# A change to a kernel

A Trainium2 kernel in raw Bass. Each change is traced through the code before it is run; then its result is given, and at the end why.

## The inputs

From the reference program:

~~~python
D_MODEL = 1024
BATCH = 1
SEQ = 1024
DEPTH = 1
HEAD_DIM = 64
CONV_WIDTH = D_MODEL // 2
CONV_K = 3
N_Q_HEADS = (D_MODEL // 2) // HEAD_DIM
N_KV_HEADS = 2
Q_PER_KV = N_Q_HEADS // N_KV_HEADS
ATTN_WIDTH = N_Q_HEADS * HEAD_DIM
KV_WIDTH = N_KV_HEADS * HEAD_DIM
MIX_WIDTH = CONV_WIDTH + ATTN_WIDTH
IN_WIDTH = 3 * CONV_WIDTH + ATTN_WIDTH + 2 * KV_WIDTH
WINDOW = 128
BLOCK = 128
N_BUCKETS = 32
MAX_DISTANCE = 128
N_EXPERTS = 32
TOP_K = 4
D_FF = D_MODEL
SWIGLU_LIMIT = 7.0
SWIGLU_ALPHA = 1.702
MOE_BLOCK = 128
EPS = 1e-5
kernel_name = "hymba_conv_swa_sink_t5_moe_block"
_drawn_inputs = setup_inputs
def setup_inputs(seed: int = 0) -> dict:
    key = jax.random.key(seed)
    ks = jax.random.split(key, 20)
    f32 = jnp.float32
    nrm = lambda k, shape, s: jax.random.normal(k, shape, f32) * s
    return {
        "x": nrm(ks[0], (BATCH, SEQ, D_MODEL), 1.0),
        "norm_mix": 1.0 + nrm(ks[1], (DEPTH, D_MODEL), 0.02),
        "w_in": nrm(ks[2], (DEPTH, D_MODEL, IN_WIDTH), D_MODEL ** -0.5),
        "b_in": nrm(ks[3], (DEPTH, IN_WIDTH), 0.02),
        "conv_w": nrm(ks[4], (DEPTH, CONV_K, CONV_WIDTH), CONV_K ** -0.5),
        "q_norm": 1.0 + nrm(ks[5], (DEPTH, HEAD_DIM), 0.02),
        "k_norm": 1.0 + nrm(ks[6], (DEPTH, HEAD_DIM), 0.02),
        "sinks": nrm(ks[7], (DEPTH, N_Q_HEADS), 1.0),
        "rel_bias": nrm(ks[8], (N_BUCKETS, N_Q_HEADS), 0.1),
        "out_norm_conv": 1.0 + nrm(ks[9], (DEPTH, CONV_WIDTH), 0.02),
        "out_norm_attn": 1.0 + nrm(ks[10], (DEPTH, ATTN_WIDTH), 0.02),
        "w_out": nrm(ks[11], (DEPTH, MIX_WIDTH, D_MODEL), MIX_WIDTH ** -0.5),
        "b_out": nrm(ks[12], (DEPTH, D_MODEL), 0.02),
        "norm_ffn": 1.0 + nrm(ks[13], (DEPTH, D_MODEL), 0.02),
        "w_router": nrm(ks[14], (DEPTH, D_MODEL, N_EXPERTS), D_MODEL ** -0.5),
        "b_router": nrm(ks[15], (DEPTH, N_EXPERTS), 0.01),
        "w1": nrm(ks[16], (DEPTH, N_EXPERTS, D_MODEL, 2 * D_FF), D_MODEL ** -0.5),
        "b1": nrm(ks[17], (DEPTH, N_EXPERTS, 2 * D_FF), 0.02),
        "w2": nrm(ks[18], (DEPTH, N_EXPERTS, D_FF, D_MODEL), D_FF ** -0.5),
        "b2": nrm(ks[19], (DEPTH, N_EXPERTS, D_MODEL), 0.02),
    }
def setup_inputs(seed=0):
    import zlib
    import numpy as np
    out = dict(_drawn_inputs(seed))
    spreads = {}
    factors = {'sinks': 5.325, 'b1': 6.852, 'b2': 7.921}
    for name, (base, spread) in spreads.items():
        noise = np.random.default_rng([zlib.crc32(name.encode()), seed]).standard_normal(out[name].shape)
        drawn = base * np.exp(spread * noise) if base else spread * noise
        out[name] = __import__('jax').numpy.asarray(drawn.astype(out[name].dtype))
    for name, factor in factors.items():
        out[name] = (out[name] * factor).astype(out[name].dtype)
    return out
~~~

## The kernel

This version passes the check below. Parts that the changes do not touch are left out, as marked.

~~~python
from contextlib import ExitStack
import numpy as np
import concourse.bass as bass
from concourse import mybir
ALU = mybir.AluOpType
ACT = mybir.ActivationFunctionType
F32 = mybir.dt.float32
BF16 = mybir.dt.bfloat16
I32 = mybir.dt.int32
U32 = mybir.dt.uint32
AX_X = mybir.AxisListType.X
P = 128
D = 1024
S = 1024
NB = S // P
KD = D // P
CW = 512
CC = CW // P
HD = 64
NH = 8
HALF = NH // 2
NKV = 2
AW = NH * HD
KVW = NKV * HD
QKV0 = 3 * CW
IN_W = 3 * CW + AW + 2 * KVW
NBUCKET = 32
MAX_DISTANCE = 128
NE = 32
TOP_K = 4
LIMIT = 7.0
ALPHA = 1.702
EPS = 1e-5
MASKED = -1e30
CAP = 256
SIZE_STEP = 8
SIZES = tuple(range(P, 209, SIZE_STEP)) + (CAP,)
PIECES = 12
P1 = 8
LOADS = PIECES // 2
PW = 256
REL_W = 384
C_ID, C_TRI, C_IOTA, C_ONES, C_E, C_PART, C_TOK, C_HOT = 0, 128, 256, 512, 640, 672, 673, 689
C_MASK = C_HOT + REL_W
C_FLIP = C_MASK + REL_W
C_W = C_FLIP + P
def constants():
    c = np.zeros((P, C_W), np.float32)
    p = np.arange(P)
    c[:, C_ID:C_ID + P] = np.eye(P)
    c[:, C_TRI:C_TRI + P] = p[:, None] < p[None, :]
    c[:, C_IOTA:C_IOTA + CAP] = np.arange(CAP)
    c[:, C_ONES:C_ONES + P] = 1.0
    c[:, C_E:C_E + NE] = np.arange(NE)
    c[:, C_PART] = p
    tok = p[:, None] + P * np.arange(NB)[None, :]
    c[:, C_TOK:C_TOK + NB] = tok // 32
    c[:, C_TOK + NB:C_TOK + 2 * NB] = tok % 32
    half = NBUCKET // 2
    rel = 255 - np.arange(REL_W)
    n = np.maximum(rel, 1).astype(np.float32)
    large = half + (np.log(n / half) / np.log(MAX_DISTANCE / half) * (NBUCKET - half)).astype(np.int32)
# ... lines 63 to 68 left out
    def __init__(self, sem, unit=1, credit=0):
        self.sem, self.unit, self.credit = sem, unit, credit
    def of(self, t):
        n = t + (1 + self.credit)
        return n if self.unit == 1 else n * self.unit
class Steps:
    def __init__(self, sem, per):
        self.sem, self.per, self.n = sem, per, 0
    def did(self, ins):
        ins.then_inc(self.sem, 1)
        self.n += 1
    def value(self, t):
        return t * self.per + self.n
# ... lines 82 to 85 left out
def head_of(s):
    return HALF * (s // HALF) + 2 * (s % 2) + s % HALF // 2
def mixer(nc, x_rows, out_rows, h2_rows, rel_rows, norm_mix, w_in, b_in, conv_w, q_norm, k_norm, sinks,
          rel_bias, out_norm_conv, out_norm_attn, w_out, b_out, norm_ffn, w_router, b_router, const,
          cst, picked, gates, before):
    ident = cst[:, C_ID:C_ID + P]
    with ExitStack() as ctx:
        def sb(name, shape, dt=F32):
            return ctx.enter_context(nc.sbuf_tensor(name, shape, dt))
        def ps(name, shape):
            return ctx.enter_context(nc.psum_tensor(name, shape, F32))
        all_sems = []
        def sem(name):
            all_sems.append(ctx.enter_context(nc.semaphore(name)))
            return all_sems[-1]
        credited = []
        def event(name, unit=1, credit=0):
            e = Event(sem(name), unit, credit)
            if credit:
                credited.append(e)
            return e
# ... lines 107 to 162 left out
        def cols(n):
            used[0] += n
            return small[:, used[0] - n:used[0]]
# ... lines 166 to 202 left out
        x_turned = [event("x_turned_a"), event("x_turned_b")]
# ... lines 204 to 281 left out
        def wait(eng, e, t):
            eng.wait_ge(e.sem, e.of(t))
        @block.sync
        def _(sp):
            w_rows = w_in[0].rearrange("(k p) n -> p k n", p=P)
            sp.dma_start(x_in[:], x_rows[0:P, :]).then_inc(x_loaded.sem, 16)
            for dst, src in early:
                sp.dma_start(dst, src).then_inc(early_loaded, 16)
            for i in range(2):
                part = slice(i * KD // 2, (i + 1) * KD // 2)
                sp.dma_start(w_in_sb[:, part, QKV0:IN_W], w_rows[:, part, QKV0:IN_W]).then_inc(qkv_w_loaded[i], 16)
            sp.dma_start(b_qkv_row[:], b_in[0, QKV0:IN_W].partition_broadcast(P)).then_inc(qkv_b_loaded, 16)
            sp.wait_ge(rel_made, 1)
            sp.dma_start(rel_rows, rel_row).then_inc(rel_stored, 16)
            def load_conv_w(c):
                for j in range(3):
                    first = j * CW + c * P
                    sp.dma_start(w_in_sb[:, :, first:first + P], w_rows[:, :, first:first + P]).then_inc(conv_w_loaded[c], 16)
            load_conv_w(0)
            sp.wait_ge(rel_stored, 16)
            slanted = bass.AP(tensor=rel_rows.tensor, offset=0, ap=[[1, P], [REL_W, NH], [1, 2 * P]])
            sp.dma_start(probs[:], slanted).then_inc(bias_loaded, 16)
            for c in range(1, CC):
                load_conv_w(c)
            for dst, src in late:
                sp.dma_start(dst, src).then_inc(late_loaded, 16)
            sp.dma_start(w_out_sb[:], w_out[0].rearrange("(k p) n -> p k n", p=P)).then_inc(out_w_loaded, 16)
            def load_block(n, rows):
                wait(sp, x_normed, n)
                sp.dma_start(x_in[:], rows).then_inc(x_loaded.sem, 16)
            def load_residual(t):
                wait(sp, x1_ready, t - 1)
                sp.dma_start(x_res[:], x_rows[bass.ds(t * P, P), :]).then_inc(res_loaded.sem, 16)
            with sp.Fori(0, NB - 1) as t:
                load_block(t, x_rows[bass.ds((t + 1) * P, P), :])
                load_residual(t)
            load_residual(NB - 1)
# ... lines 319 to 440 left out
            def mean(ss, ms, width):
                return nc.vector.tensor_scalar(ms, ss, 1.0 / width, EPS, ALU.mult, ALU.add)
# ... lines 443 to 496 left out
            def then_wait(t, ins):
                vstep.did(ins)
                dve.wait_ge(vstep.sem, vstep.value(t))
# ... lines 500 to 632 left out
            def turn_x(n, i):
                for k in range(4 * i, 4 * i + 4):
                    last = pe.transpose(ps_c[:, i, (k % 4) * P:(k % 4 + 1) * P], xn[:, k * P:(k + 1) * P], ident)
                last.then_inc(x_turned[i].sem, 1)
# ... lines 637 to 766 left out
                one_block(t, True)
            one_block(NB - 1, False)
def experts(nc, h2_rows, out_rows, w1, b1, w2, b2, cst, picked, gates, before):
    ident = cst[:, C_ID:C_ID + P]
    ones = cst[:, C_ONES:C_ONES + P]
    last_size = len(SIZES) - 1
    second_rows = ((SIZES.index(144), 16), (SIZES.index(192), 64), (last_size, P))
    with ExitStack() as ctx:
        def sb(name, shape, dt=F32):
            return ctx.enter_context(nc.sbuf_tensor(name, shape, dt))
        def ps(name, shape):
            return ctx.enter_context(nc.psum_tensor(name, shape, F32))
        def sem(name):
            return ctx.enter_context(nc.semaphore(name))
        credited = []
        def event(name, unit=1, credit=0):
            e = Event(sem(name), unit, credit)
            if credit:
                credited.append(e)
            return e
        def wait(eng, e, t):
            eng.wait_ge(e.sem, e.of(t))
        w_slot = sb("w_slot", [P, LOADS, KD, 2 * PW])
        b1T = sb("b1T", [P, 2 * P1, NE])
        b2T = sb("b2T", [P, KD, NE])
        b1_cur = sb("b1_cur", [P, 2 * P1])
        b2_cur = sb("b2_cur", [P, KD])
        place = sb("place", [P, NB, NE])
        gate_parts = sb("gate_parts", [P, NB, 3, NE], BF16)
        base_row = sb("base_row", [P, P])
        job_row = sb("job_row", [1, 2 * P], I32)
        jobs = sb("jobs", [1, 2], I32)
        iota_b = sb("iota_b", [P, CAP], BF16)
        place_cur = sb("place_cur", [P, NB])
        token = sb("token", [P, NB])
        match = sb("match", [P, NB, CAP], BF16)
        entry = sb("entry", [P, NB, 5], BF16)
        list_sb = sb("list_sb", [P, 2, 5])
        gate_next = sb("gate_next", [P, 2])
        idx_next = sb("idx_next", [P, 2], I32)
        gate_cur = sb("gate_cur", [P, 2])
        idx_cur = sb("idx_cur", [P, 2], I32)
        x_got = sb("x_got", [P, 2, D])
        xT = sb("xT", [P, KD, CAP])
        glu = sb("glu", [P, 3, CAP])
        lin = sb("lin", [P, 3, CAP])
        sig = sb("sig", [P, 3, CAP])
        act_T = sb("act_T", [P, P1, CAP])
        yT = sb("yT", [P, KD, CAP])
        b2_rows = yT[:].rearrange("p m n -> p (m n)")[:, 0:D]
        y_rows = sb("y_rows", [P, 2, D])
        carrier = sb("carrier", [P, 3])
        counts = sb("counts", [P, NE])
        rank = sb("rank", [P, NB, NE])
        other = sb("other", [P, NB, NE])
        n_jobs = sb("n_jobs", [P, NE])
        over = sb("over", [P, 2, NE])
        last_job = sb("last_job", [P, NE])
# ... lines 825 to 831 left out
        earlier = sb("earlier", [P, P])
        order = sb("order", [P, P])
        ends = sb("ends", [1, len(SIZES)], I32)
        narrow = sb("narrow", [P, 8])
        ps_unit = [ps(f"ps_unit{i}", [P, 2, CAP]) for i in range(3)]
        ps_list = ps("ps_list", [P, 512])
        ps_x = [ps(f"ps_x{i}", [P, 2, CAP]) for i in range(2)]
        ps_y = [ps(f"ps_y{i}", [P, 2, 2, P]) for i in range(2)]
        biases_turned = sem("biases_turned")
        biases_read = sem("biases_read")
        carrier_cleared = sem("carrier_cleared")
        buffers = sem("expert_buffers_cleared")
        counters_copied = sem("counters_copied")
        ranked = sem("ranked")
        fields_ready = sem("fields_ready")
        keys_spread = sem("keys_spread")
        order_ready = sem("order_ready")
        fields_spread = sem("fields_spread")
        table_ready = sem("table_ready")
        rstep = Steps(sem("routing_step"), 0)
        units_cleared = sem("units_cleared")
        place_taken = event("place_taken")
        entry_ready = event("entry_ready")
        matched = event("matched")
        gate_summed = event("gate_summed")
        listed = event("listed")
        list_read = event("list_read")
        idx_ready = event("idx_ready")
        gathered_a = event("gathered_a", 16)
        gathered_b = event("gathered_b", 16)
        x_turned = [event(f"x_rows_turned{i}") for i in range(4)]
        xT_ready = [event(f"xT_ready{i}") for i in range(4)]
        w_loaded = [event(f"w_loaded{i}", 16) for i in range(LOADS)]
        unit_done = [event(f"unit_done{p}", 1, 1) for p in range(PIECES)]
        unit_read = [event(f"unit_read{p}", 1, 1) for p in range(PIECES)]
        b1_ready = event("b1_ready")
        cur_ready = event("cur_ready")
        b2_ready = event("b2_ready")
        glu_ready = [event(f"glu_ready{p}") for p in range(P1)]
        sig_ready = [event(f"sig_ready{p}") for p in range(P1)]
        scaled = [event(f"scaled{p}") for p in range(P1)]
        act_ready = [event(f"act_ready{p}") for p in range(P1)]
        y_turned = [event(f"y_turned{i}") for i in range(4)]
        y_read = [event(f"y_read{i}", 1, 1) for i in range(4)]
        pool_moved = Event(sem("pool_moved"), 32, 1)
        carried = [event(f"carried{i}", 1, 1) for i in range(2)]
        TABLES = 4
        block = ctx.enter_context(nc.Block())
        def job_loop(eng):
            eng.wait_ge(table_ready, TABLES)
            n = eng.value_load(jobs[0:1, 0:1], min_val=1, max_val=NE + S * TOP_K // CAP)
            return eng.Fori(0, n)
        def expert_of(eng, q):
            return eng.value_load(job_row[0:1, bass.ds(q, 1)], min_val=0, max_val=NE - 1)
        def size_at(q):
            return job_row[0:1, bass.ds(q + P, 1)]
        def size_of(eng, q):
            return eng.value_load(size_at(q), min_val=0, max_val=last_size)
        @block.sync
        def _(sp):
            def load_pieces(i, e):
                w, first = (w1, 2 * i * PW) if 2 * i < P1 else (w2, (2 * i - P1) * PW)
                src = w[0, e, :, first:first + 2 * PW].rearrange("o (k p) f -> p (o k) f", p=P)
                sp.dma_start(w_slot[:, i, :, :], src).then_inc(w_loaded[i].sem, 16)
            sp.wait_ge(pool_moved.sem, 32)
            with job_loop(sp) as q:
                e = expert_of(sp, q)
                for i in range(LOADS):
                    wait(sp, unit_done[2 * i + 1], q - 1)
                    load_pieces(i, bass.ds(e, 1))
        @block.gpsimd
        def _(pool):
            pool.dma_start(y_rows[0:NE, :, :].rearrange("e h f -> e (h f)"), b1[0]).then_inc(pool_moved.sem, 16)
            pool.dma_start(b2_rows[0:NE, :], b2[0]).then_inc(pool_moved.sem, 16)
            for e in credited:
                pool.sem_inc(e.sem, e.unit * e.credit)
            nc.gpsimd.memset(carrier[:], 0.0).then_inc(carrier_cleared, 1)
            nc.gpsimd.memset(x_got[:], 0.0).then_inc(buffers, 1)
            pool.wait_ge(carrier_cleared, 1)
            def second_block(size, move):
                (small, a), (middle, b), (_, c) = second_rows
                with pool.If(size > small):
                    with pool.If(size > middle):
                        move(c)
                    with pool.Else():
                        move(b)
                with pool.Else():
                    move(a)
            def carry_wait(q, i):
                wait(pool, carried[i], q - 1)
                nc.gpsimd.tensor_tensor(carrier[:, i:i + 1], carrier[:, 2:3], carrier[:, 2:3],
                                        ALU.add).then_inc(carried[i].sem, 1)
            def get(done, i, n):
                nc.gpsimd.indirect_dma_start(
                    out=x_got[0:n, i, :], out_offset=None, in_=h2_rows,
                    in_offset=bass.IndirectOffsetOnAxis(ap=idx_next[0:n, i:i + 1], axis=0)).then_inc(done.sem, 16)
            def gather(t):
                get(gathered_a, 0, P)
                second_block(size_of(pool, t), lambda n: get(gathered_b, 1, n))
            def scatter(t):
                def put(i, n):
                    nc.gpsimd.indirect_dma_start(
                        out=out_rows, out_offset=bass.IndirectOffsetOnAxis(ap=idx_cur[0:n, i:i + 1], axis=0),
                        in_=y_rows[0:n, i, :], in_offset=None, compute_op=ALU.add).then_inc(pool_moved.sem, 16)
                put(0, P)
                second_block(size_of(pool, t), lambda n: put(1, n))
            pool.wait_ge(buffers, 1)
            wait(pool, idx_ready, 0)
            get(gathered_a, 0, P)
            get(gathered_b, 1, P)
            with job_loop(pool) as q:
                wait(pool, x_turned[3], q)
                wait(pool, idx_ready, q + 1)
                carry_wait(q, 0)
                gather(q + 1)
                wait(pool, pool_moved, q - 1)
                wait(pool, y_read[3], q)
                carry_wait(q, 1)
                scatter(q)
            pool.wait_ge(gathered_a.sem, 16)
            n = pool.value_load(jobs[0:1, 0:1], min_val=1, max_val=NE + S * TOP_K // CAP)
            wait(pool, pool_moved, n - 1)
        @block.scalar
        def _(act):
            nc.scalar.copy(iota_b[:], cst[:, C_IOTA:C_IOTA + CAP]).then_inc(counters_copied, 1)
            nc.scalar.copy(entry[:, :, 0], cst[:, C_TOK:C_TOK + NB]).then_inc(counters_copied, 1)
            nc.scalar.copy(entry[:, :, 1], cst[:, C_TOK + NB:C_TOK + 2 * NB]).then_inc(counters_copied, 1)
            for bank in (*(u[:].rearrange("p u n -> p (u n)") for u in ps_unit),
                         *(y[:].rearrange("p h u n -> p (h u n)") for y in ps_y)):
                nc.scalar.activation(bank, cst[:, 0:2 * CAP], ACT.Copy, scale=0.0).then_inc(units_cleared, 1)
            act.wait_ge(biases_read, 3)
            with job_loop(act) as q:
                e = expert_of(act, q)
                wait(act, unit_read[PIECES - 1], q - 1)
                nc.scalar.copy(b2_cur[:], b2T[:, :, bass.ds(e, 1)].rearrange("p m o -> p (m o)")).then_inc(b2_ready.sem, 1)
                for p in range(P1):
                    wait(act, glu_ready[p], q)
                    nc.scalar.activation(sig[:, p % 3, :], glu[:, p % 3, :], ACT.Sigmoid,
                                         scale=ALPHA).then_inc(sig_ready[p].sem, 1)
                wait(act, b2_ready, q)
                for p in range(P1, PIECES):
                    wait(act, unit_done[p], q)
                    for u in range(2):
                        m = 2 * (p - P1) + u
                        last = nc.scalar.activation(yT[:, m, :], ps_unit[p % 3][:, u, :], ACT.Identity,
                                                    bias=b2_cur[:, m:m + 1])
                    last.then_inc(unit_read[p].sem, 1)
        @block.vector
        def _(dve):
            v = nc.vector
            def then_wait(ins):
                rstep.did(ins)
                dve.wait_ge(rstep.sem, rstep.n)
            def match_tokens(t, e, base):
                v.tensor_scalar(place_cur[:], place[:, :, e].rearrange("p b o -> p (b o)"),
                                base, None, ALU.subtract).then_inc(place_taken.sem, 1)
                v.tensor_copy(entry[:, :, 2:5], gate_parts[:, :, :, e].rearrange("p b g o -> p b (g o)"))
                wait(dve, place_taken, t)
                for b in range(NB):
                    last = v.tensor_scalar(match[:, b, :], iota_b[:], place_cur[:, b:b + 1], None, ALU.is_equal)
                last.then_inc(matched.sem, 1)
            def read_list(t):
                wait(dve, listed, t)
                lists = ps_list[:, 0:10].rearrange("p (h f) -> p h f", h=2)
                v.tensor_copy(list_sb[:], lists).then_inc(list_read.sem, 1)
                wait(dve, list_read, t)
                v.scalar_tensor_tensor(out=idx_next[:], in0=list_sb[:, :, 0], scalar=32.0, in1=list_sb[:, :, 1],
                                       op0=ALU.mult, op1=ALU.add).then_inc(idx_ready.sem, 1)
                v.tensor_reduce(gate_next[:], list_sb[:, :, 2:5], AX_X, ALU.add).then_inc(gate_summed.sem, 1)
# ... lines 1001 to 1033 left out
            assert SIZES[:-1] == tuple(SIZES[0] + SIZE_STEP * i for i in range(last_size))
            then_wait(v.tensor_scalar(limits[:, 0, :], cst[:, C_IOTA:C_IOTA + last_size], float(SIZE_STEP), float(SIZES[0]),
                                      ALU.mult, ALU.add))
            then_wait(v.tensor_scalar(limits[:, 1, :], limits[:, 0, :], narrow[:, 4:5], None, ALU.is_lt))
            then_wait(v.tensor_reduce(fields[:, 1:2], limits[:, 1, :], AX_X, ALU.add))
            v.tensor_scalar(narrow[:, 5:6], narrow[:, 0:1], NE - 0.5, 4096.0, ALU.is_gt, ALU.mult)
            then_wait(v.scalar_tensor_tensor(out=narrow[:, 6:7], in0=fields[:, 1:2], scalar=-float(P), in1=job,
                                             op0=ALU.mult, op1=ALU.add))
            then_wait(v.tensor_tensor(order_key[:], narrow[:, 5:6], narrow[:, 6:7], ALU.add))
            then_wait(v.tensor_scalar(reached[:, 0, :], cst[:, C_IOTA:C_IOTA + len(SIZES)], float(P),
                                      float(P * (1 - last_size)), ALU.mult, ALU.add))
            v.tensor_scalar(reached[:, 1, :], reached[:, 0, :], order_key[:], None, ALU.is_gt).then_inc(fields_ready, 1)
            dve.wait_ge(keys_spread, 1)
            then_wait(v.tensor_scalar(earlier[:], ps_list[:, 2 * P:3 * P], order_key[:], None, ALU.is_lt))
            then_wait(v.tensor_reduce(order_rank[:], earlier[:], AX_X, ALU.add))
            v.tensor_copy(ends[:], ps_list[0:1, 3 * P:3 * P + len(SIZES)]).then_inc(table_ready, 1)
            v.tensor_scalar(order[:], cst[:, C_IOTA:C_IOTA + P], order_rank[:], None, ALU.is_equal).then_inc(order_ready, 1)
            dve.wait_ge(fields_spread, 1)
            v.tensor_copy(jobs[0:1, 0:1], last_job[0:1, NE - 1:NE]).then_inc(table_ready, 1)
            v.tensor_copy(job_row[:], ps_list[0:1, P:3 * P]).then_inc(table_ready, 1)
            v.tensor_copy(base_row[:], ps_list[:, 3 * P:4 * P]).then_inc(table_ready, 1)
            dve.wait_ge(table_ready, TABLES)
            match_tokens(0, bass.ds(expert_of(dve, 0), 1), base_row[:, 0:1])
            def read_xT(t, i):
                wait(dve, x_turned[i], t)
                v.tensor_copy(xT[:, 2 * i:2 * i + 2, :], ps_x[i % 2][:]).then_inc(xT_ready[i].sem, 1)
            def clip(q, p):
                wait(dve, unit_done[p], q)
                v.tensor_scalar(glu[:, p % 3, :], ps_unit[p % 3][:, 0, :], b1_cur[:, 2 * p:2 * p + 1], LIMIT,
                                ALU.add, ALU.min).then_inc(glu_ready[p].sem, 1)
                v.tensor_scalar(lin[:, p % 3, :], ps_unit[p % 3][:, 1, :], b1_cur[:, 2 * p + 1:2 * p + 2], LIMIT + 1.0,
                                ALU.add, ALU.min).then_inc(unit_read[p].sem, 1)
            def finish(q, p):
                wait(dve, sig_ready[p], q)
                v.tensor_tensor(sig[:, p % 3, :], sig[:, p % 3, :], glu[:, p % 3, :], ALU.mult).then_inc(scaled[p].sem, 1)
                wait(dve, scaled[p], q)
                v.scalar_tensor_tensor(out=act_T[:, p, :], in0=lin[:, p % 3, :], scalar=1.0 - LIMIT, in1=sig[:, p % 3, :],
                                       op0=ALU.max, op1=ALU.mult).then_inc(act_ready[p].sem, 1)
            def read_y(q, i):
                wait(dve, y_turned[i], q)
                for h in range(2):
                    last = v.tensor_scalar(y_rows[:, h, i * PW:(i + 1) * PW],
                                           ps_y[i % 2][:, h, :, :].rearrange("p u c -> p (u c)"),
                                           gate_cur[:, h:h + 1], None, ALU.mult)
                last.then_inc(y_read[i].sem, 1)
            dve.wait_ge(biases_turned, 1)
            turned = ps_x[0][:].rearrange("p a b -> p (a b)").rearrange("p (j u e) -> p j u e", u=2, e=NE)
            b1_units = b1T[:].rearrange("p (j u) e -> p j u e", u=2)
            v.tensor_copy(b1_units[:, :, 0, :], turned[:, :, 0, :]).then_inc(biases_read, 1)
            v.tensor_scalar(b1_units[:, :, 1, :], turned[:, :, 1, :], 1.0, None, ALU.add).then_inc(biases_read, 1)
            v.tensor_copy(b2T[:], ps_x[1][:].rearrange("p a b -> p (a b)")[:, 0:KD * NE].rearrange(
                "p (m e) -> p m e", e=NE)).then_inc(biases_read, 1)
            read_list(0)
            for i in range(4):
                read_xT(0, i)
            dve.wait_ge(biases_read, 3)
            with job_loop(dve) as q:
                e = expert_of(dve, q)
                e_next = expert_of(dve, q + 1)
                v.tensor_copy(b1_cur[:], b1T[:, :, bass.ds(e, 1)].rearrange("p m o -> p (m o)")).then_inc(b1_ready.sem, 1)
                wait(dve, b1_ready, q)
                for p in range(P1):
                    if p >= 1:
# ... lines 1097 to 1100 left out
                    if p == 3:
                        wait(dve, gate_summed, q)
                        wait(dve, pool_moved, q - 1)
                        v.tensor_copy(idx_cur[:], idx_next[:])
                        v.tensor_copy(gate_cur[:], gate_next[:]).then_inc(cur_ready.sem, 1)
                        wait(dve, cur_ready, q)
                        read_list(q + 1)
                finish(q, P1 - 1)
                for i in range(4):
                    if i >= 1:
                        read_y(q, i - 1)
                    read_xT(q + 1, i)
                read_y(q, 3)
        @block.tensor
        def _(pe):
            def list_tokens(t):
                wait(pe, matched, t)
                for h in range(2):
                    for b in range(NB):
                        last = pe.matmul(ps_list[:, 5 * h:5 * h + 5], match[:, b, h * P:(h + 1) * P], entry[:, b, :],
                                         start=(b == 0), stop=(b == NB - 1))
                last.then_inc(listed.sem, 1)
            def turn_x(t, i):
                if i == 0:
                    wait(pe, gathered_a, t)
                    wait(pe, gathered_b, t)
                if i >= 2:
                    wait(pe, xT_ready[i - 2], t)
                for c in range(2):
                    for h in range(2):
                        k = 2 * i + c
                        last = pe.transpose(ps_x[i % 2][:, c, h * P:(h + 1) * P], x_got[:, h, k * P:(k + 1) * P], ident)
                last.then_inc(x_turned[i].sem, 1)
            def turn_y(q, i, n):
                wait(pe, unit_read[P1 + i], q)
                wait(pe, y_read[(i + 2) % 4], q - 1 if i < 2 else q)
                for u in range(2):
                    for h in range(1 if n <= P else 2):
                        last = pe.transpose(ps_y[i % 2][:, h, u, :], yT[:, 2 * i + u, h * P:(h + 1) * P], ident)
                last.then_inc(y_turned[i].sem, 1)
            def piece(q, p, n):
# ... lines 1142 to 1145 left out
                for u in range(2):
                    for k in range(KD):
# ... lines 1148 to 1155 left out
                        last = pe.matmul(ps_unit[p % 3][:, u, 0:n], w, moving[:, k, 0:n],
                                         start=(k == 0), stop=(k == KD - 1))
                last.then_inc(unit_done[p].sem, 1)
            def run_job(q, n):
                for p in range(PIECES):
# ... lines 1161 to 1166 left out
                    if p > P1:
                        if p == PIECES - 1:
                            turn_x(q + 1, 2)
                        turn_y(q, p - P1 - 1, n)
                turn_x(q + 1, 3)
                turn_y(q, 3, n)
            def run_size(v, lo, hi):
                with pe.If(lo < hi):
                    with pe.Fori(lo, hi) as q:
                        run_job(q, SIZES[v])
            pe.matmul(ps_list[:, 0:NB * NE], cst[:, C_TRI:C_TRI + P], picked[:].rearrange("p b e -> p (b e)"),
                      start=True, stop=False)
            pe.matmul(ps_list[:, 0:NB * NE], ones, before[:, 0:NB, :].rearrange("p b e -> p (b e)"),
                      start=False, stop=True)
            pe.matmul(ps_list[:, NB * NE:NB * NE + NE], ones, before[:, NB, :], start=True, stop=True).then_inc(ranked, 1)
            pe.wait_ge(pool_moved.sem, 32)
            for m in range(2 * P1):
                first = (m // 2) * PW + m % 2
# ... lines 1185 to 1192 left out
            pe.matmul(ps_list[:, 3 * P:3 * P + len(SIZES)], ones, reached[:, 1, :], start=True,
                      stop=True).then_inc(keys_spread, 1)
            pe.wait_ge(order_ready, 1)
            for f in range(3):
# ... lines 1197 to 1199 left out
            list_tokens(0)
            pe.wait_ge(biases_read, 3)
            pe.wait_ge(units_cleared, 5)
            for i in range(4):
                turn_x(0, i)
            pe.wait_ge(table_ready, TABLES)
            most = NE + S * TOP_K // CAP
            at = [0] + [pe.value_load(ends[0:1, i:i + 1], min_val=0, max_val=most) for i in range(len(SIZES))]
            for i in range(len(SIZES)):
                run_size(last_size - i, at[i], at[i + 1])
def program(nc, x, norm_mix, w_in, b_in, conv_w, q_norm, k_norm, sinks, rel_bias, out_norm_conv,
            out_norm_attn, w_out, b_out, norm_ffn, w_router, b_router, w1, b1, w2, b2, const, out):
    x_rows = x.rearrange("o s d -> (o s) d")
    out_rows = out.rearrange("o s d -> (o s) d")
    h2_rows = nc.dram_tensor("h2_rows", (S, D), F32, kind="Internal").ap()
    rel_rows = nc.dram_tensor("rel_rows", (NH, REL_W), F32, kind="Internal").ap()
    with ExitStack() as ctx:
        cst = ctx.enter_context(nc.sbuf_tensor("cst", [P, C_HOT], F32))
        picked = ctx.enter_context(nc.sbuf_tensor("picked", [P, NB, NE], F32))
        gates = ctx.enter_context(nc.sbuf_tensor("gates", [P, NB, NE], F32))
        before = ctx.enter_context(nc.sbuf_tensor("before", [P, NB + 1, NE], F32))
        mixer(nc, x_rows, out_rows, h2_rows, rel_rows, norm_mix, w_in, b_in, conv_w, q_norm, k_norm, sinks,
              rel_bias, out_norm_conv, out_norm_attn, w_out, b_out, norm_ffn, w_router, b_router, const,
              cst, picked, gates, before)
        experts(nc, h2_rows, out_rows, w1, b1, w2, b2, cst, picked, gates, before)
_INS = ["x", "norm_mix", "w_in", "b_in", "conv_w", "q_norm", "k_norm", "sinks", "rel_bias", "out_norm_conv",
        "out_norm_attn", "w_out", "b_out", "norm_ffn", "w_router", "b_router", "w1", "b1", "w2", "b2"]
def kernel(**inputs):
# ... lines 1228 to 1233 left out
    for name in _INS:
        a = _np.ascontiguousarray(inputs[name])
        arrays[f"in_{name}_dram"] = a
        args.append(nc.dram_tensor(f"in_{name}_dram", a.shape, _mybir.dt.from_np(a.dtype), kind="ExternalInput").ap())
    const = constants()
    arrays["const_dram"] = const
    args.append(nc.dram_tensor("const_dram", const.shape, F32, kind="ExternalInput").ap())
    args.append(nc.dram_tensor("out_dram", (1, S, D), F32, kind="ExternalOutput").ap())
# ... lines 1242 to 1245 left out
~~~

## The check

Each version is built for the chip and then run in the instruction-level simulator with its race detector on. The run must end, and the outputs must be finite and agree with the reference within bounds. A version can fail by a data race, a semaphore race, a deadlock, NaN or inf, wrong values, a read of memory that it has not written, or a refusal by the build. The simulator fills memory that was never written with NaN and refuses most reads of bytes that still belong to an earlier tile.

## Change 1, to the kernel above

~~~diff
--- before.py
+++ after.py
@@ -39,8 +39,13 @@
 P1 = 8
 LOADS = PIECES // 2
 PW = 256
+LW = 2 * PW
+W1_LOADS = P1 // 2
+PARTS = 3
+BIAS_W = 3 * D
 REL_W = 384
-C_ID, C_TRI, C_IOTA, C_ONES, C_E, C_PART, C_TOK, C_HOT = 0, 128, 256, 512, 640, 672, 673, 689
+C_ID, C_TRI, C_IOTA, C_ONES, C_E, C_PART, C_TOK, C_HOT = 0, 128, 256, 512, 640, 672, 673, 690
+C_EXPERT = C_HOT - 1
 C_MASK = C_HOT + REL_W
 C_FLIP = C_MASK + REL_W
 C_W = C_FLIP + P
@@ -53,6 +58,7 @@
     c[:, C_ONES:C_ONES + P] = 1.0
     c[:, C_E:C_E + NE] = np.arange(NE)
     c[:, C_PART] = p
+    c[:, C_EXPERT] = p % NE
     tok = p[:, None] + P * np.arange(NB)[None, :]
     c[:, C_TOK:C_TOK + NB] = tok // 32
     c[:, C_TOK + NB:C_TOK + 2 * NB] = tok % 32
@@ -770,6 +776,7 @@
     ident = cst[:, C_ID:C_ID + P]
     ones = cst[:, C_ONES:C_ONES + P]
     last_size = len(SIZES) - 1
+    most_jobs = NE + S * TOP_K // CAP
     second_rows = ((SIZES.index(144), 16), (SIZES.index(192), 64), (last_size, P))
     with ExitStack() as ctx:
         def sb(name, shape, dt=F32):
@@ -791,9 +798,13 @@
         b2T = sb("b2T", [P, KD, NE])
         b1_cur = sb("b1_cur", [P, 2 * P1])
         b2_cur = sb("b2_cur", [P, KD])
+        bias_rows = sb("bias_rows", [PARTS * NE, BIAS_W])
+        bias_parts = sb("bias_parts", [PARTS * NE, BIAS_W], BF16)
+        chosen = sb("chosen", [PARTS * NE, P], BF16)
         place = sb("place", [P, NB, NE])
         gate_parts = sb("gate_parts", [P, NB, 3, NE], BF16)
         base_row = sb("base_row", [P, P])
+        expert_row = sb("expert_row", [P, P])
         job_row = sb("job_row", [1, 2 * P], I32)
         jobs = sb("jobs", [1, 2], I32)
         iota_b = sb("iota_b", [P, CAP], BF16)
@@ -812,6 +823,7 @@
         lin = sb("lin", [P, 3, CAP])
         sig = sb("sig", [P, 3, CAP])
         act_T = sb("act_T", [P, P1, CAP])
+        act_rows = sb("act_rows", [P, 2, PW])
         yT = sb("yT", [P, KD, CAP])
         b2_rows = yT[:].rearrange("p m n -> p (m n)")[:, 0:D]
         y_rows = sb("y_rows", [P, 2, D])
@@ -837,6 +849,10 @@
         ps_list = ps("ps_list", [P, 512])
         ps_x = [ps(f"ps_x{i}", [P, 2, CAP]) for i in range(2)]
         ps_y = [ps(f"ps_y{i}", [P, 2, 2, P]) for i in range(2)]
+        ps_hid = [ps_unit[i][:].rearrange("p u n -> p (u n)") for i in range(2)]
+        ps_act = ps_unit[2][:].rearrange("p c (u n) -> p c u n", u=2)
+        ps_out = [y[:].rearrange("p h u n -> p (h u n)") for y in ps_y]
+        ps_rows = [x[:].rearrange("p c (h n) -> p (c h) n", h=2) for x in ps_x]
         biases_turned = sem("biases_turned")
         biases_read = sem("biases_read")
         carrier_cleared = sem("carrier_cleared")
@@ -850,6 +866,8 @@
         table_ready = sem("table_ready")
         rstep = Steps(sem("routing_step"), 0)
         units_cleared = sem("units_cleared")
+        parts_loaded = sem("bias_parts_loaded")
+        part_made = sem("bias_part_made")
         place_taken = event("place_taken")
         entry_ready = event("entry_ready")
         matched = event("matched")
@@ -873,14 +891,30 @@
         act_ready = [event(f"act_ready{p}") for p in range(P1)]
         y_turned = [event(f"y_turned{i}") for i in range(4)]
         y_read = [event(f"y_read{i}", 1, 1) for i in range(4)]
+        w_used = [unit_done[2 * i + 1] for i in range(LOADS)]
+        chosen_ready = event("chosen_ready")
+        hid_read = [event(f"hid_read{c}", 1, 1) for c in range(W1_LOADS)]
+        out_read = [event(f"out_read{m}", 1, 1) for m in range(2)]
+        min_ready = [event(f"min_ready{c}") for c in range(W1_LOADS)]
+        sigmoid_ready = [event(f"sigmoid_ready{c}") for c in range(W1_LOADS)]
+        gated_ready = [event(f"gated_ready{c}") for c in range(W1_LOADS)]
+        rows_ready = [event(f"rows_ready{c}") for c in range(W1_LOADS)]
+        act_turned = [event(f"act_turned{c}") for c in range(W1_LOADS)]
+        actT_ready = [event(f"actT_ready{c}") for c in range(W1_LOADS)]
         pool_moved = Event(sem("pool_moved"), 32, 1)
+        rows_moved = Event(sem("rows_moved"), 16, 1)
         carried = [event(f"carried{i}", 1, 1) for i in range(2)]
-        TABLES = 4
+        TABLES = 5
         block = ctx.enter_context(nc.Block())
         def job_loop(eng):
             eng.wait_ge(table_ready, TABLES)
-            n = eng.value_load(jobs[0:1, 0:1], min_val=1, max_val=NE + S * TOP_K // CAP)
+            n = eng.value_load(jobs[0:1, 0:1], min_val=1, max_val=most_jobs)
             return eng.Fori(0, n)
+        def job_counts(eng):
+            eng.wait_ge(table_ready, TABLES)
+            wide = eng.value_load(ends[0:1, last_size - 1:last_size], min_val=0, max_val=most_jobs)
+            narrow_jobs = eng.value_load(jobs[0:1, 1:2], min_val=0, max_val=most_jobs)
+            return wide, narrow_jobs
         def expert_of(eng, q):
             return eng.value_load(job_row[0:1, bass.ds(q, 1)], min_val=0, max_val=NE - 1)
         def size_at(q):
@@ -897,7 +931,7 @@
             with job_loop(sp) as q:
                 e = expert_of(sp, q)
                 for i in range(LOADS):
-                    wait(sp, unit_done[2 * i + 1], q - 1)
+                    wait(sp, w_used[i], q - 1)
                     load_pieces(i, bass.ds(e, 1))
         @block.gpsimd
         def _(pool):
@@ -939,18 +973,50 @@
             wait(pool, idx_ready, 0)
             get(gathered_a, 0, P)
             get(gathered_b, 1, P)
-            with job_loop(pool) as q:
-                wait(pool, x_turned[3], q)
-                wait(pool, idx_ready, q + 1)
-                carry_wait(q, 0)
-                gather(q + 1)
-                wait(pool, pool_moved, q - 1)
-                wait(pool, y_read[3], q)
-                carry_wait(q, 1)
-                scatter(q)
+            wait(pool, gathered_a, 0)
+            wait(pool, gathered_b, 0)
+            pool.dma_start(bias_rows[0:NE, 0:2 * D], b1[0]).then_inc(rows_moved.sem, 16)
+            pool.dma_start(bias_rows[0:NE, 2 * D:BIAS_W], b2[0]).then_inc(parts_loaded, 16)
+            for g in range(1, PARTS):
+                pool.dma_start(bias_rows[g * NE:(g + 1) * NE, 0:2 * D], b1[0]).then_inc(parts_loaded, 16)
+                pool.dma_start(bias_rows[g * NE:(g + 1) * NE, 2 * D:BIAS_W], b2[0]).then_inc(parts_loaded, 16)
+            pool.wait_ge(rows_moved.sem, 16)
+            pool.wait_ge(parts_loaded, 16 * (2 * PARTS - 1))
+            for g in range(PARTS):
+                rows = slice(0, (PARTS - g) * NE)
+                if g > 0:
+                    nc.gpsimd.tensor_tensor(bias_rows[rows, :], bias_rows[rows, :], bias_parts[rows, :],
+                                            ALU.subtract).then_inc(part_made, 1)
+                    pool.wait_ge(part_made, 2 * g)
+                nc.gpsimd.tensor_copy(bias_parts[rows, :], bias_rows[rows, :]).then_inc(part_made, 1)
+                pool.wait_ge(part_made, 2 * g + 1)
+            wide, narrow_jobs = job_counts(pool)
+            with pool.If(wide > 0):
+                with pool.Fori(0, wide) as q:
+                    wait(pool, x_turned[3], q)
+                    wait(pool, idx_ready, q + 1)
+                    carry_wait(q, 0)
+                    gather(q + 1)
+                    wait(pool, pool_moved, q - 1)
+                    wait(pool, y_read[3], q)
+                    carry_wait(q, 1)
+                    scatter(q)
+            with pool.If(narrow_jobs > 0):
+                with pool.Fori(0, narrow_jobs) as t:
+                    q = t + wide
+                    wait(pool, x_turned[3], q)
+                    wait(pool, idx_ready, q + 1)
+                    carry_wait(q, 0)
+                    get(gathered_a, 0, P)
+                    wait(pool, rows_moved, t - 1)
+                    wait(pool, out_read[1], t)
+                    carry_wait(q, 1)
+                    nc.gpsimd.indirect_dma_start(
+                        out=out_rows, out_offset=bass.IndirectOffsetOnAxis(ap=idx_cur[:, 0:1], axis=0),
+                        in_=y_rows[:, 0, :], in_offset=None, compute_op=ALU.add).then_inc(rows_moved.sem, 16)
             pool.wait_ge(gathered_a.sem, 16)
-            n = pool.value_load(jobs[0:1, 0:1], min_val=1, max_val=NE + S * TOP_K // CAP)
-            wait(pool, pool_moved, n - 1)
+            wait(pool, pool_moved, wide - 1)
+            wait(pool, rows_moved, narrow_jobs - 1)
         @block.scalar
         def _(act):
             nc.scalar.copy(iota_b[:], cst[:, C_IOTA:C_IOTA + CAP]).then_inc(counters_copied, 1)
@@ -960,7 +1026,7 @@
                          *(y[:].rearrange("p h u n -> p (h u n)") for y in ps_y)):
                 nc.scalar.activation(bank, cst[:, 0:2 * CAP], ACT.Copy, scale=0.0).then_inc(units_cleared, 1)
             act.wait_ge(biases_read, 3)
-            with job_loop(act) as q:
+            def wide_job(q):
                 e = expert_of(act, q)
                 wait(act, unit_read[PIECES - 1], q - 1)
                 nc.scalar.copy(b2_cur[:], b2T[:, :, bass.ds(e, 1)].rearrange("p m o -> p (m o)")).then_inc(b2_ready.sem, 1)
@@ -976,6 +1042,23 @@
                         last = nc.scalar.activation(yT[:, m, :], ps_unit[p % 3][:, u, :], ACT.Identity,
                                                     bias=b2_cur[:, m:m + 1])
                     last.then_inc(unit_read[p].sem, 1)
+            def narrow_job(t, q):
+                for c in range(W1_LOADS):
+                    wait(act, min_ready[c], t)
+                    nc.scalar.activation(sig[:, c % 2, :], glu[:, c % 2, :], ACT.Sigmoid,
+                                         scale=ALPHA).then_inc(sigmoid_ready[c].sem, 1)
+                wait(act, cur_ready, q)
+                for m in range(2):
+                    wait(act, w_used[W1_LOADS + m], q)
+                    nc.scalar.activation(y_rows[:, 0, m * LW:(m + 1) * LW], ps_out[m], ACT.Identity,
+                                         scale=gate_cur[:, 0:1]).then_inc(out_read[m].sem, 1)
+            wide, narrow_jobs = job_counts(act)
+            with act.If(wide > 0):
+                with act.Fori(0, wide) as q:
+                    wide_job(q)
+            with act.If(narrow_jobs > 0):
+                with act.Fori(0, narrow_jobs) as t:
+                    narrow_job(t, t + wide)
         @block.vector
         def _(dve):
             v = nc.vector
@@ -1047,6 +1130,8 @@
             then_wait(v.tensor_scalar(earlier[:], ps_list[:, 2 * P:3 * P], order_key[:], None, ALU.is_lt))
             then_wait(v.tensor_reduce(order_rank[:], earlier[:], AX_X, ALU.add))
             v.tensor_copy(ends[:], ps_list[0:1, 3 * P:3 * P + len(SIZES)]).then_inc(table_ready, 1)
+            v.tensor_tensor(jobs[0:1, 1:2], last_job[0:1, NE - 1:NE],
+                            ps_list[0:1, 3 * P + last_size - 1:3 * P + last_size], ALU.subtract).then_inc(table_ready, 1)
             v.tensor_scalar(order[:], cst[:, C_IOTA:C_IOTA + P], order_rank[:], None, ALU.is_equal).then_inc(order_ready, 1)
             dve.wait_ge(fields_spread, 1)
             v.tensor_copy(jobs[0:1, 0:1], last_job[0:1, NE - 1:NE]).then_inc(table_ready, 1)
@@ -1054,6 +1139,7 @@
             v.tensor_copy(base_row[:], ps_list[:, 3 * P:4 * P]).then_inc(table_ready, 1)
             dve.wait_ge(table_ready, TABLES)
             match_tokens(0, bass.ds(expert_of(dve, 0), 1), base_row[:, 0:1])
+            then_wait(v.tensor_copy(expert_row[:], ps_list[:, P:2 * P]))
             def read_xT(t, i):
                 wait(dve, x_turned[i], t)
                 v.tensor_copy(xT[:, 2 * i:2 * i + 2, :], ps_x[i % 2][:]).then_inc(xT_ready[i].sem, 1)
@@ -1087,7 +1173,7 @@
             for i in range(4):
                 read_xT(0, i)
             dve.wait_ge(biases_read, 3)
-            with job_loop(dve) as q:
+            def wide_job(q):
                 e = expert_of(dve, q)
                 e_next = expert_of(dve, q + 1)
                 v.tensor_copy(b1_cur[:], b1T[:, :, bass.ds(e, 1)].rearrange("p m o -> p (m o)")).then_inc(b1_ready.sem, 1)
@@ -1111,6 +1197,71 @@
                         read_y(q, i - 1)
                     read_xT(q + 1, i)
                 read_y(q, 3)
+            def match_narrow(t, e, base):
+                v.tensor_scalar(place_cur[:], place[:, :, e].rearrange("p b o -> p (b o)"),
+                                base, None, ALU.subtract).then_inc(place_taken.sem, 1)
+                v.tensor_copy(entry[:, :, 2:5], gate_parts[:, :, :, e].rearrange("p b g o -> p b (g o)"))
+                wait(dve, place_taken, t)
+                for b in range(NB):
+                    last = v.tensor_scalar(match[:, b, 0:P], iota_b[:, 0:P], place_cur[:, b:b + 1], None, ALU.is_equal)
+                last.then_inc(matched.sem, 1)
+            def read_narrow_list(t):
+                wait(dve, listed, t)
+                v.tensor_copy(list_sb[:, 0, :], ps_list[:, 0:5]).then_inc(list_read.sem, 1)
+                wait(dve, list_read, t)
+                v.scalar_tensor_tensor(out=idx_next[:, 0:1], in0=list_sb[:, 0, 0:1], scalar=32.0, in1=list_sb[:, 0, 1:2],
+                                       op0=ALU.mult, op1=ALU.add).then_inc(idx_ready.sem, 1)
+                v.tensor_reduce(gate_next[:, 0:1], list_sb[:, 0, 2:5], AX_X, ALU.add).then_inc(gate_summed.sem, 1)
+            def clip_rows(t, q, c):
+                wait(dve, w_used[c], q)
+                pairs = ps_hid[c % 2].rearrange("p (f u) -> p f u", u=2)
+                v.tensor_scalar(glu[:, c % 2, :], pairs[:, :, 0], LIMIT, None, ALU.min).then_inc(min_ready[c].sem, 1)
+                v.tensor_scalar(lin[:, c % 2, :], pairs[:, :, 1], LIMIT, -LIMIT, ALU.min,
+                                ALU.max).then_inc(hid_read[c].sem, 1)
+            def finish_rows(t, c):
+                wait(dve, sigmoid_ready[c], t)
+                v.tensor_tensor(sig[:, c % 2, :], sig[:, c % 2, :], glu[:, c % 2, :],
+                                ALU.mult).then_inc(gated_ready[c].sem, 1)
+                wait(dve, gated_ready[c], t)
+                v.scalar_tensor_tensor(out=act_rows[:, c % 2, :], in0=lin[:, c % 2, :], scalar=1.0, in1=sig[:, c % 2, :],
+                                       op0=ALU.add, op1=ALU.mult).then_inc(rows_ready[c].sem, 1)
+            def read_actT(t, c):
+                wait(dve, act_turned[c], t)
+                v.tensor_copy(act_T[:, 2 * c:2 * c + 2, 0:P], ps_act[:, c % 2, :, :]).then_inc(actT_ready[c].sem, 1)
+            def read_rows(t, i):
+                wait(dve, x_turned[i], t)
+                first = 4 * (i // 2)
+                v.tensor_copy(xT[:, first:first + 4, 0:P], ps_rows[i // 2]).then_inc(xT_ready[i].sem, 1)
+            def narrow_job(t, q):
+                e_next = expert_of(dve, q + 1)
+                wait(dve, w_used[LOADS - 1], q - 1)
+                v.tensor_scalar(chosen[:], cst[0:PARTS * NE, C_EXPERT:C_EXPERT + 1].broadcast_to([PARTS * NE, P]),
+                                expert_row[0:PARTS * NE, bass.ds(q, 1)], None, ALU.is_equal).then_inc(chosen_ready.sem, 1)
+                for c in range(W1_LOADS):
+                    clip_rows(t, q, c)
+                    if c >= 1:
+                        read_actT(t, c - 1)
+                    if c == 0:
+                        match_narrow(q + 1, bass.ds(e_next, 1), base_row[:, bass.ds(q + 1, 1)])
+                    finish_rows(t, c)
+                    if c == 1:
+                        wait(dve, gate_summed, q)
+                        wait(dve, rows_moved, t - 1)
+                        v.tensor_copy(idx_cur[:, 0:1], idx_next[:, 0:1])
+                        v.tensor_copy(gate_cur[:, 0:1], gate_next[:, 0:1]).then_inc(cur_ready.sem, 1)
+                        wait(dve, cur_ready, q)
+                        read_narrow_list(q + 1)
+                read_actT(t, W1_LOADS - 1)
+                read_rows(q + 1, 1)
+                read_rows(q + 1, 3)
+            wide, narrow_jobs = job_counts(dve)
+            with dve.If(wide > 0):
+                with dve.Fori(0, wide) as q:
+                    wide_job(q)
+            with dve.If(narrow_jobs > 0):
+                wait(dve, pool_moved, wide - 1)
+                with dve.Fori(0, narrow_jobs) as t:
+                    narrow_job(t, t + wide)
         @block.tensor
         def _(pe):
             def list_tokens(t):
@@ -1170,6 +1321,65 @@
                         turn_y(q, p - P1 - 1, n)
                 turn_x(q + 1, 3)
                 turn_y(q, 3, n)
+            def list_rows(t):
+                wait(pe, matched, t)
+                for b in range(NB):
+                    last = pe.matmul(ps_list[:, 0:5], match[:, b, 0:P], entry[:, b, :], start=(b == 0), stop=(b == NB - 1))
+                last.then_inc(listed.sem, 1)
+            def turn_rows(t, i):
+                if i == 1:
+                    wait(pe, gathered_a, t)
+                for c in range(4):
+                    k = 4 * (i // 2) + c
+                    last = pe.transpose(ps_rows[i // 2][:, c, :], x_got[:, 0, k * P:(k + 1) * P], ident)
+                last.then_inc(x_turned[i].sem, 1)
+            def turn_act(t, c):
+                wait(pe, rows_ready[c], t)
+                if c >= 2:
+                    wait(pe, actT_ready[c - 2], t)
+                for u in range(2):
+                    last = pe.transpose(ps_act[:, c % 2, u, :], act_rows[:, c % 2, u * P:(u + 1) * P], ident)
+                last.then_inc(act_turned[c].sem, 1)
+            def first_layer(t, q, c):
+                wait(pe, w_loaded[c], q)
+                wait(pe, hid_read[(c + 2) % W1_LOADS], t - 1 if c < 2 else t)
+                for k in range(KD):
+                    if c == 0 and k % 4 == 0:
+                        wait(pe, xT_ready[2 * (k // 4) + 1], q)
+                    pe.matmul(ps_hid[c % 2], xT[:, k, 0:P], w_slot[:, c, k, :], start=(k == 0), stop=False)
+                if c == 0:
+                    wait(pe, chosen_ready, t)
+                pe.matmul(ps_hid[c % 2], chosen[:], bias_parts[:, c * LW:(c + 1) * LW],
+                          start=False, stop=True).then_inc(w_used[c].sem, 1)
+            def second_layer(t, q, m, ks):
+                for k in ks:
+                    if k == 0:
+                        wait(pe, w_loaded[W1_LOADS + m], q)
+                        wait(pe, out_read[m], t - 1)
+                    if m == 0 and k % 2 == 0:
+                        wait(pe, actT_ready[k // 2], t)
+                    pe.matmul(ps_out[m], act_T[:, k, 0:P], w_slot[:, W1_LOADS + m, k, :], start=(k == 0), stop=False)
+            def add_out_bias(q, m):
+                first = 2 * D + m * LW
+                pe.matmul(ps_out[m], chosen[:], bias_parts[:, first:first + LW],
+                          start=False, stop=True).then_inc(w_used[W1_LOADS + m].sem, 1)
+            def narrow_job(t, q):
+                first_layer(t, q, 0)
+                first_layer(t, q, 1)
+                list_rows(q + 1)
+                turn_act(t, 0)
+                first_layer(t, q, 2)
+                turn_act(t, 1)
+                first_layer(t, q, 3)
+                turn_act(t, 2)
+                second_layer(t, q, 0, range(0, 6))
+                turn_act(t, 3)
+                turn_rows(q + 1, 1)
+                turn_rows(q + 1, 3)
+                second_layer(t, q, 1, range(0, 6))
+                for m in range(2):
+                    second_layer(t, q, m, range(6, KD))
+                    add_out_bias(q, m)
             def run_size(v, lo, hi):
                 with pe.If(lo < hi):
                     with pe.Fori(lo, hi) as q:
@@ -1203,10 +1413,16 @@
             for i in range(4):
                 turn_x(0, i)
             pe.wait_ge(table_ready, TABLES)
-            most = NE + S * TOP_K // CAP
-            at = [0] + [pe.value_load(ends[0:1, i:i + 1], min_val=0, max_val=most) for i in range(len(SIZES))]
-            for i in range(len(SIZES)):
+            at = [0] + [pe.value_load(ends[0:1, i:i + 1], min_val=0, max_val=most_jobs) for i in range(last_size)]
+            for i in range(last_size):
                 run_size(last_size - i, at[i], at[i + 1])
+            wide, narrow_jobs = job_counts(pe)
+            pe.wait_ge(part_made, 2 * PARTS - 1)
+            with pe.If(narrow_jobs > 0):
+                wait(pe, y_read[2], wide - 1)
+                wait(pe, y_read[3], wide - 1)
+                with pe.Fori(0, narrow_jobs) as t:
+                    narrow_job(t, t + wide)
 def program(nc, x, norm_mix, w_in, b_in, conv_w, q_norm, k_norm, sinks, rel_bias, out_norm_conv,
             out_norm_attn, w_out, b_out, norm_ffn, w_router, b_router, w1, b1, w2, b2, const, out):
     x_rows = x.rearrange("o s d -> (o s) d")
~~~

### Trace

1. Hunks in order.
- Constants: `LW=512`, `W1_LOADS=4`, `PARTS=3`, `BIAS_W=3072`; `C_HOT` 689→690, `C_EXPERT=689`, filled with `p % NE`.
- `most_jobs = 48`.
- New SBUF: `bias_rows` [96,3072] f32, `bias_parts` bf16, `chosen`, `expert_row`, `act_rows`.
- PSUM views `ps_hid`, `ps_act`, `ps_out`, `ps_rows`; no new banks.
- New semaphores and events; `w_used` aliases `unit_done[odd]`; `rows_moved` unit 16; `TABLES=5`; `job_counts`.
- SP: rename only.
- Pool: bias loads, three-part split, wide and narrow loops.
- ACT, DVE, PE: wide and narrow loops; DVE writes `jobs[0,1]` and `expert_row`.

2. SBUF space, bytes per partition: `w_slot` 98304; `b1T` 2048; `b2T` 1024; `place` 1024; `gate_parts` 1536; `base_row` 512; `job_row` 1024; `iota_b` 512; `match` 4096; `x_got`, `xT`, `act_T`, `yT`, `y_rows` 8192 each, 40960; `glu`, `lin`, `sig` 9216; `rank`, `other` 2048; `earlier`, `order` 1024; small tensors about 1200; `cst` 2760, `picked`, `gates`, `before` 3200. That is about 170500. New: 12288+6144+256+512+2048 = 21248, total about 191700. The Trainium skill page "SBUF — State Buffer" gives about 208 KiB usable, so some 20 KiB remain for seven unprinted lines. The mixer grows by 4 bytes; its total cannot be formed. Semaphores: about 90 plus 33 new, under the 256 on the core, of which some are reserved.

3. `TABLES`: increments come from `ends`, `jobs[0,1]`, `jobs[0,0]`, `job_row`, `base_row`: five. `jobs[0,1]` reads `ps_list` column 3P+10 before the `order_ready` increment that lets PE overwrite it. With 12 sizes `last_size=11`; `ends[10]` counts jobs larger than size 0, so narrow = total − wide. One PSUM input, legal.

4. `expert_row` reads `ps_list[:, P:2P]` after `match_tokens(0, ...)`, whose last instruction increments `matched`. PE's `list_tokens(0)` waits on `matched` only, then writes `ps_list[:, 0:10]`. Is the copy ordered against those matmuls? The copy comes after the increment and carries only `rstep`; PE does not wait on `rstep`. The copy does not wait on `listed`; `read_list(0)` comes later. `ps_list` is [P,512] f32, one bank, all quadrants. The Trainium skill page "PSUM — Partial Sum Buffer" states that two engines on one bank × quadrant collide even at disjoint columns. Lines 1197 to 1199 are left out, but they precede `list_tokens(0)` and run before `fields_spread`, hence before this copy. So DVE reads the bank while PE may write it: the bytes differ (128..255 against 0..9), the bank is the same. Both become ready at the same moment, the completion of the last `match` write. This is a bank conflict in the prologue.

5. Pool bias split. `rows_moved` is 16 after the first load, `parts_loaded` reaches 80 from five DMAs, waited in full. `part_made`: copy →1, subtract →2, copy →3, subtract →4, copy →5; each waited; PE waits 5. Rows 64..95 keep part 0, 32..63 part 1, 0..31 part 2; `chosen` selects `p % 32 == e` in all three groups, so the sum rebuilds the bias. All bytes read are written first.

6. `rows_moved.of(t-1) = (t+1)*16`: t=0 →16, met by the bias load; t=1 →32, first scatter; final `(narrow+1)*16`. Each scatter waits for the previous one, so one DMA is in flight per wait.

7. Event counts across the switch. Narrow jobs increment `x_turned[1]`, `[3]`, `xT_ready[1]`, `[3]`, `gathered_a`, `w_used[0..5]`, `matched`, `listed`, `idx_ready`, `gate_summed`, `cur_ready` once each, and wait only on those. `w_used[c].of(q) = q+2`: credit 1 plus q+1 jobs. `hid_read`: t=0, c=0 waits `hid_read[2]` ≥ 1, the credit; c=2 waits `hid_read[0]` ≥ 2, after `clip_rows(0,0)`. `out_read[1].of(t)=t+2`. Counts agree.

8. Deadlock in a narrow job? PE: layer 0, layer 1, `list_rows(q+1)` needs `matched`, given by DVE at c=0. `turn_act(0)` needs `finish_rows(0)`. DVE c=1: `clip_rows(1)`, `read_actT(0)`, `finish_rows(1)`, list read. `second_layer(0, 0..5)` needs `actT_ready[0..2]`; `read_actT(2)` follows `clip_rows(3)`, which needs layer 3, already issued. `turn_rows(q+1,1)` needs the gather, which needs `idx_ready(q+1)` from c=1. No cycle.

9. `ps_act` is one bank, `ps_unit[2]`, with halves `c % 2`. `turn_act(t,c)` waits `actT_ready[c-2]`, not `[c-1]`. Can `turn_act(1)` write while `read_actT(0)` reads? `turn_act(1)` waits `rows_ready[1]`, incremented by DVE after `read_actT(0)` in its queue, so that read precedes it in the DVE's FIFO. The same holds for c=2,3. Across jobs `turn_act(t+1,0)` follows `second_layer` k=6, which waited `actT_ready[3]`. Closed.

10. Same-engine reuse. ACT's sigmoid at c=2 overwrites `sig[0]` read by `finish_rows(0)`; it waits `min_ready[2]`, incremented later on DVE. `finish_rows(c)` reads `lin` written by `clip_rows(c)` without waiting on `hid_read[c]`: the waits are `sigmoid_ready`, which derives from the earlier `glu` write, and `gated_ready`, a later DVE instruction. The wide `finish` has that shape, and `gated_ready` completes after the `lin` write in a FIFO queue. `act_rows[0]` at c=2 is overwritten after `read_actT(1)`, which waited `act_turned[1]`, later than `turn_act(0)`.

11. `ps_rows`: `turn_rows(q+1,1)` overwrites `ps_x[0]` last read by `read_rows(q,1)`; `first_layer` waited `xT_ready[1]`, `[3]` at q. `xT` overwrite follows `x_turned`, after the first layers on PE. `ps_out[0]` is read by ACT after `w_used[4]` while PE writes `ps_out[1]`, another bank.

12. `y_rows[:,0]` written by ACT after `cur_ready(q)`, which follows `rows_moved(t-1)` or, at t=0, `pool_moved(wide-1)`. `gate_cur` overwrite at job t+1 follows `rows_moved(t)`, whose scatter waited `out_read[1]`. The first narrow scatter against the last wide scatter: `out_read[1]` follows `cur_ready`, which follows the `pool_moved` wait. Ordered.

13. Switch to narrow on PE: first layer writes `ps_unit[0]`, last read by ACT at piece 9; `turn_y(q,3)` waited `unit_read[11]`. Pool's last wide trip gathers both blocks, drained by `turn_x`. `x_got[:,0]` regather waits `x_turned[3]`. Interleaved groups `ps_out[0]`, `ps_out[1]` are in separate banks; each opens with `start`. A bf16 bias matmul closes an fp32 group into fp32 PSUM, an operand pair of matching dtype. Numerics: `clamp(lin,±7)+1` equals the wide form; the interleaved gate/linear layout matches `first = ... + m % 2`. `piece` and `run_job` are partly left out.

14. Weighing. Counts close and no cycle appears. The one unordered pair is step 4: the `expert_row` copy from `ps_list` against `list_tokens(0)` matmuls into the same bank, unordered on every schedule and reached before any job. The bytes are disjoint, so the finding rests on the bank being the unit of conflict. Lesser risks are a build refusal of a new operand, such as the register-offset scalar or `broadcast_to`, which nothing printed shows illegal. The forecast is a PSUM bank conflict reported as a data race.

Verdict before the run: it fails with a data race (chance of passing: 30 in 100).

### Result

The version failed with a data race.

~~~text
PsumBankConflict: PSUM bank conflict (core 0): PE WRITE(ps_list) and the earlier DVE READ(ps_list) both use PSUM bank 3, partitions 0-31, and nothing orders them: the earlier instruction is DVE instruction #607 and engine PE is only synchronized with DVE instructions through #606.
Prior Instruction I-1855 : DVE TensorCopy out=[dt.float32@expert_row_set:[[128, 128], [1, 128]]] in=[dt.float32@ps_list_set+128:[[512, 128], [1, 128]]]  update:S[routing_step]++1
Current Instruction I-2203 :  PE Matmult wait:S[matched]>=1 out=[dt.float32@ps_list_set:[[512, 128], [1, 5]]] in=[dt.bfloat16@entry_set:[[40, 128], [1, 5]], dt.bfloat16@match_set:[[2048, 128], [1, 128]]] start_tensor_calc=True stop_tensor_calc=False tile_size=(128, 128) tile_position=(0, 0) 
~~~

## Trying a fix

Step 4 of the trace found this fault. DVE instruction #607 is its `expert_row` copy from `ps_list`; PE's `list_tokens(0)` waits only for `matched`, which covers DVE through #606. The copy must complete before the last `match` write raises `matched`.

~~~diff
--- before.py
+++ after.py
@@ -1139,6 +1139,6 @@
             v.tensor_copy(base_row[:], ps_list[:, 3 * P:4 * P]).then_inc(table_ready, 1)
             dve.wait_ge(table_ready, TABLES)
+            then_wait(v.tensor_copy(expert_row[:], ps_list[:, P:2 * P]))
             match_tokens(0, bass.ds(expert_of(dve, 0), 1), base_row[:, 0:1])
-            then_wait(v.tensor_copy(expert_row[:], ps_list[:, P:2 * P]))
             def read_xT(t, i):
                 wait(dve, x_turned[i], t)
~~~

The copy still reads after `fields_spread`, and `then_wait` completes it before `match_tokens(0, ...)` starts, so the wait for `matched` now orders PE's write after it. No count or space total changes, and PE need not advance for `routing_step` to rise, so no cycle appears. The remaining risk is a fault in the narrow loops that the prologue failure hid: a race at the switch, an operand form or values. The printed counts and buffer reuses there close. Chance of passing: 80 in 100.

The patched version passed the check.

The run confirms that the moved copy passes the whole check (the patched version was not run on a chip). The patch cures the fault: `matched` now releases PE's write only after the bank read. It gives up the copy's overlap with `list_tokens(0)`, which was the conflict itself. The try says the copy "must complete before" that increment; placed after `read_list(0)`, which waits on `listed`, it would be ordered too.

## Why change 1 failed

The rule comes from the Trainium skill page "PSUM — Partial Sum Buffer": two engines may not use one bank × quadrant at once, even at disjoint columns. Before the change, `dve.wait_ge(table_ready, TABLES)` stood between the `job_row` and `base_row` reads of `ps_list` and `match_tokens`, so `matched` covered them.

A chip would be harmed where the two accesses overlap in time (not run): the page reports `PSUM_COLLISION`, status 1004, and mostly wrong data for a colliding reader.

The trace in hindsight. Step 4 decided it. The first result settles step 14's doubts: accesses to disjoint columns of one bank × quadrant do conflict, and the build accepted the new operands and the space.

Step 2 is false in "plus 33 new": the change adds `parts_loaded`, `part_made`, `chosen_ready`, `rows_moved`, 2 `out_read` and seven groups of 4, which is 34. Its "about 90" is also too low: the printed lines of `experts` already hold 106 semaphores, so the total over the printed lines is 140, still under the 256 on the core, of which some are reserved.

Step 7 is false in "wait only on those": of the events counted by `q`, the narrow jobs also wait on `place_taken`, `list_read`, `carried` and `w_loaded`. Each of these rises once per job too, so the counts still agree. Step 11 names `read_rows(q,1)` as the last reader of `ps_x[0]`. After a wide job it is `read_xT(q,2)`, which the wait for `xT_ready[3]` also covers.

Step 2's space total rested on estimates and left-out lines. Step 13's "drained by `turn_x`" rested partly on the left-out lines of `run_job`. The failing run stopped at `list_tokens(0)`, before the jobs; the patched version passed with the lines of steps 5 to 13 unchanged, so the check found no second fault there. That pass does not prove each step's argument by itself.

To carry over. When a raw Bass change adds a VectorE or ScalarE access to a PSUM bank × quadrant that TensorE also writes, compare its place in the queue with the increment that releases the next matmul into that bank × quadrant. Where that increment rides on a compute instruction of the same engine, place the access between the wait on the previous matmul into the bank × quadrant and that increment, or make it wait on the next matmul's completion and stand before the increment that releases the matmul after it, even at disjoint columns.
